# A change to a kernel

A Trainium2 kernel in Tile. Each change is traced through the code before it is run; then its result is given, and at the end why.

## The inputs

From the reference program:

~~~python
D_MODEL = 1024
BATCH = 1
SEQ = 2048
DEPTH = 1
HEAD_DIM = 64
ATTN_WIDTH = D_MODEL // 2
CONV_WIDTH = D_MODEL // 4
POOL_WIDTH = D_MODEL // 4
MIX_WIDTH = ATTN_WIDTH + CONV_WIDTH + POOL_WIDTH
N_Q_HEADS = ATTN_WIDTH // HEAD_DIM
N_KV_HEADS = 2
KV_WIDTH = N_KV_HEADS * HEAD_DIM
CONV_K = 3
POOL_WINDOWS = (2, 4, 8, 16)
POOL_GROUP = POOL_WIDTH // len(POOL_WINDOWS)
IN_WIDTH = ATTN_WIDTH + 2 * KV_WIDTH + 3 * CONV_WIDTH + POOL_WIDTH
D_FF = 4 * D_MODEL
WINDOW = 128
BLOCK = 128
N_BUCKETS = 32
MAX_DISTANCE = 128
EPS = 1e-6
NEG = -1e30
kernel_name = "hymba_style_conv_swa_pool_hybrid"
_drawn_inputs = setup_inputs
def setup_inputs(seed: int = 0) -> dict:
    key = jax.random.key(seed)
    ks = jax.random.split(key, 14)
    f32 = jnp.float32
    nrm = lambda k, shape, s: jax.random.normal(k, shape, f32) * s
    return {
        "x": nrm(ks[0], (BATCH, SEQ, D_MODEL), 1.0),
        "norm1": 1.0 + nrm(ks[1], (DEPTH, D_MODEL), 0.02),
        "w_in": nrm(ks[2], (DEPTH, D_MODEL, IN_WIDTH), D_MODEL ** -0.5),
        "conv_w": nrm(ks[3], (DEPTH, CONV_K, CONV_WIDTH), CONV_K ** -0.5),
        "sinks": nrm(ks[4], (DEPTH, N_Q_HEADS), 0.5),
        "pool_w": nrm(ks[5], (DEPTH, len(POOL_WINDOWS), POOL_GROUP, POOL_GROUP), POOL_GROUP ** -0.5),
        "pool_scale": 1.0 + nrm(ks[6], (DEPTH, POOL_WIDTH), 0.02),
        "w_out": nrm(ks[7], (DEPTH, MIX_WIDTH, D_MODEL), MIX_WIDTH ** -0.5),
        "norm2": 1.0 + nrm(ks[8], (DEPTH, D_MODEL), 0.02),
        "w1": nrm(ks[9], (DEPTH, D_MODEL, D_FF), D_MODEL ** -0.5),
        "w2": nrm(ks[10], (DEPTH, D_FF, D_MODEL), D_FF ** -0.5),
        "rel_bias": nrm(ks[11], (N_BUCKETS, N_Q_HEADS), 0.2),
        "final_norm": 1.0 + nrm(ks[12], (D_MODEL,), 0.02),
    }
def setup_inputs(seed=0):
    import zlib
    import numpy as np
    out = dict(_drawn_inputs(seed))
    spreads = {}
    factors = {'norm1': 3.039,
     'sinks': 64.0,
     'pool_scale': 30.387,
     'norm2': 13.27,
     'rel_bias': 3.468,
     'final_norm': 8.313}
    for name, (base, spread) in spreads.items():
        noise = np.random.default_rng([zlib.crc32(name.encode()), seed]).standard_normal(out[name].shape)
        drawn = base * np.exp(spread * noise) if base else spread * noise
        out[name] = __import__('jax').numpy.asarray(drawn.astype(out[name].dtype))
    for name, factor in factors.items():
        out[name] = (out[name] * factor).astype(out[name].dtype)
    return out
~~~

## The kernel

This version passes the check below.

~~~python
import math
from contextlib import ExitStack
import numpy as np
import concourse.bass as bass
import concourse.tile as tile
from concourse import mybir
from concourse._compat import with_exitstack
from concourse.masks import make_identity
F32 = mybir.dt.float32
F32R = mybir.dt.float32r
I32 = mybir.dt.int32
AF = mybir.ActivationFunctionType
ALU = mybir.AluOpType
AX = mybir.AxisListType
PSUM = bass.MemoryType.PSUM
DRAM = bass.MemoryType.DRAM
P = 128
D = 1024
KC = D // P
S = 2048
T = 512
NB = S // T
HD = 64
NH = 8
NKV = 2
DFF = 4096
NBUCKET = 32
MAXDIST = 128
WINDOW = 128
EPS = 1e-6
NEG = -1e30
POOL_WINDOWS = (2, 4, 8, 16)
ELEN = 384
PG1, PG2, PGF = 0, 8, 16
PCW = 24
PPS = 30
PIW = 32
PIC = 34
PSK = PIC + 32
NPAR = PSK + NH
IN_ORDER = (4, 5, 0, 1, 12, 13, 2, 3, 8, 10, 6, 9, 11, 7)
HALF = S // 2
NBK = HALF // T
FCH = 8
FPC = DFF // FCH // P
def f32(ap):
    return ap.bitcast(F32)
@with_exitstack
def tile_trunk(
    ctx: ExitStack,
    tc: tile.TileContext,
    xT: bass.AP,
    win: bass.AP,
    wout: bass.AP,
    w1: bass.AP,
    w2: bass.AP,
    par: bass.AP,
    rel: bass.AP,
    oneh: bass.AP,
    pw: bass.AP,
    outT: bass.AP,
):
    nc = tc.nc
    pe, act, dve, gp, sp = nc.tensor, nc.scalar, nc.vector, nc.gpsimd, nc.sync
    cst = ctx.enter_context(tc.tile_pool(name="cst", bufs=1, side="left"))
    wp = ctx.enter_context(tc.tile_pool(name="wp", bufs=2, side="left"))
    dr = ctx.enter_context(tc.tile_pool(name="dr", bufs=1, space=DRAM))
    def opened(name, **kw):
        st = ExitStack()
        return st.enter_context(tc.tile_pool(name=name, reuse_waits="tile", **kw)), st
    seq = []
    for b in range(NB):
        seq += [win[c] for c in IN_ORDER]
        seq += [wout[c] for c in range(KC)]
    for h in range(2):
        for c in range(FCH):
            seq.append(w1[c * FPC])
            if c:
                seq += [w2[c - 1, i] for i in range(4)]
            seq += [w1[c * FPC + f] for f in range(1, FPC)]
        seq += [w2[FCH - 1, i] for i in range(4)]
    raws, parts = [], []
    SPLIT_LEAD = 2
    pH = None
    def w_load():
        i = len(raws)
        if i < len(seq):
            t = wp.tile([P, D], F32, tag="raw", name=f"wr{i}", bufs=2)
            sp.dma_start(t, seq[i])
            raws.append(t)
    def w_split(eng=gp):
        i = len(parts)
        r = raws[i].rearrange("p (k c) -> p k c", k=KC)
        if i < len(seq) - 1:
            hi = wp.tile([P, KC, P], F32R, tag="whi", name=f"wh{i}", bufs=3)
            lo = wp.tile([P, KC, P], F32R, tag="wlo", name=f"wl{i}", bufs=3)
            act.copy(hi, r)
            eng.tensor_tensor(out=lo, in0=r, in1=f32(hi), op=ALU.subtract)
            parts.append(([hi[:, m] for m in range(KC)], [lo[:, m] for m in range(KC)]))
            return
        his, los = [], []
        for d in range(2):
            hi = pH.tile([P, FPC, P], F32R, tag=f"hh0_{d}", name=f"wh{i}_{d}")
            lo = pH.tile([P, FPC, P], F32R, tag=f"hl0_{d}", name=f"wl{i}_{d}")
            rd = r[:, d * FPC : (d + 1) * FPC]
            act.copy(hi, rd)
            eng.tensor_tensor(out=lo, in0=rd, in1=f32(hi), op=ALU.subtract)
            his += [hi[:, m] for m in range(FPC)]
            los += [lo[:, m] for m in range(FPC)]
        parts.append((his, los))
    used = [0]
    late = []
    def w_next(ahead=SPLIT_LEAD):
        i = used[0]
        used[0] += 1
        while len(parts) <= min(i + ahead, len(seq) - 1):
            while len(raws) <= min(len(parts) + 1, len(seq) - 1):
                w_load()
            w_split()
        flush()
        return parts[i]
    def flush():
        while late:
            late.pop(0)()
    def mm3(ps, hi, lo, xh, xl, first, last):
        pe.matmul(ps, hi, xh, start=first, stop=False)
        pe.matmul(ps, hi, xl, start=False, stop=False)
        pe.matmul(ps, lo, xh, start=False, stop=last)
    prm = cst.tile([P, NPAR], F32, name="prm")
    ident = cst.tile([P, P], F32, name="ident")
    ones = cst.tile([P, 1], F32, name="ones")
    rstd2 = cst.tile([P, S // P], F32, name="rstd2")
    x1s = [[dr.tile([P, T], F32, name=f"x1s_{b}_{k}") for k in range(KC)] for b in range(NB)]
    esc = dr.tile([NH, P, ELEN], F32, name="esc")
    pA, sA = opened("pA", bufs=1, side="right")
    pB, sB = opened("pB", bufs=1, side="left")
    ps_mm, s1 = opened("ps_mm", bufs=3, space=PSUM)
    ps_sc, s2 = opened("ps_sc", bufs=1, space=PSUM)
    ps_tr, s3 = opened("ps_tr", bufs=2, space=PSUM)
    ps_av, s4 = opened("ps_av", bufs=1, space=PSUM)
    def tmp(name):
        return pB.tile([P, T], F32, tag="tmp", name=name, bufs=4)
    def rstd_of(accs, r, psp, tag, name):
        n = accs[0].shape[-1] // P
        ps = psp.tile([P, T], F32, tag=tag, name=f"pst_{name}")
        for j in range(n):
            for m, acc in enumerate(accs):
                pe.matmul(
                    ps[:, j : j + 1], acc[:, j * P : (j + 1) * P], ones, start=(m == 0), stop=(m == len(accs) - 1)
                )
        v = cst.tile([P, 4], F32, tag="nv", name=f"nv_{name}", bufs=2)[:, :n]
        y = cst.tile([P, 4], F32, tag="ny", name=f"ny_{name}", bufs=2)[:, :n]
        t = cst.tile([P, 4], F32, tag="nt", name=f"nt_{name}", bufs=2)[:, :n]
        dve.tensor_scalar(out=v, in0=ps[:, :n], scalar1=EPS, scalar2=None, op0=ALU.add)
        dve.tensor_scalar(
            out=y.bitcast(I32), in0=v.bitcast(I32), scalar1=-0.5, scalar2=1597463007.0,
            op0=ALU.mult, op1=ALU.add,
        )
        dve.tensor_scalar(out=v, in0=v, scalar1=-0.5, scalar2=None, op0=ALU.mult)
        for it in range(3):
            dve.tensor_tensor(out=t, in0=y, in1=y, op=ALU.mult)
            dve.tensor_tensor(out=t, in0=t, in1=v, op=ALU.mult)
            dve.scalar_tensor_tensor(
                out=(r if it == 2 else y), in0=t, scalar=1.5, in1=y, op0=ALU.add, op1=ALU.mult
            )
    def bcast(r, out, psp, tag, name):
        n = r.shape[-1]
        ps = psp.tile([P, T], F32, tag=tag, name=f"pbc_{name}")
        for j in range(n):
            pe.matmul(ps[:, j * P : (j + 1) * P], r[:, j : j + 1].to_broadcast([P, P]), ident, start=True, stop=True)
        if out is None:
            return ps[:, : n * P]
        act.copy(out, ps[:, : n * P])
        return out
    xr, xhl, rbs, nacc = {}, {}, {}, {}
    def norm_load(b, k):
        t = pA.tile([P, T], F32, tag="xr", name=f"xr{b}_{k}", bufs=KC)
        sp.dma_start(t, xT[k * P : (k + 1) * P, b * T : (b + 1) * T])
        xr[b, k] = t
    def norm_square(b, k, eng):
        if k == 0:
            nacc[b] = pB.tile([P, T], F32, tag="acc", name=f"acc{b}")
            act.activation(nacc[b], xr[b, k], AF.Square)
            return
        sq = tmp(f"sq{b}_{k}")
        act.activation(sq, xr[b, k], AF.Square)
        eng.tensor_tensor(out=nacc[b], in0=nacc[b], in1=sq, op=ALU.add)
    nr = {}
    def norm_rstd(b):
        nr[b] = cst.tile([P, 4], F32, tag="nr", name=f"r1_{b}", bufs=2)
        rstd_of([nacc[b]], nr[b], ps_tr, "tr", f"n1_{b}")
    def norm_bcast(b):
        rbs[b] = pB.tile([P, T], F32, tag="rb", name=f"rb{b}")
        bcast(nr[b], rbs[b], ps_tr, "tr", f"n1_{b}")
    def norm_apply(b, k):
        if k == 0:
            xhl[b] = (
                pA.tile([P, KC, T], F32R, tag="xh", name=f"xh{b}"), pA.tile([P, KC, T], F32R, tag="xl", name=f"xl{b}")
            )
        xh, xl = xhl[b]
        g = prm[:, PG1 + k : PG1 + k + 1]
        if b == 0:
            act.activation(xh[:, k], xr[b, k], AF.Copy, scale=g)
            dve.scalar_tensor_tensor(
                out=xl[:, k], in0=xr[b, k], scalar=g, in1=f32(xh[:, k]), op0=ALU.mult, op1=ALU.subtract
            )
            return
        hf = tmp(f"hf{b}_{k}")
        dve.scalar_tensor_tensor(out=hf, in0=xr[b, k], scalar=g, in1=rbs[b], op0=ALU.mult, op1=ALU.mult)
        act.copy(xh[:, k], hf)
        dve.tensor_tensor(out=xl[:, k], in0=hf, in1=f32(xh[:, k]), op=ALU.subtract)
    dve.memset(ones, 1.0 / D)
    warm = cst.tile([P, 1], F32, name="warm")
    act.dma_start(prm, par)
    act.activation(warm, ones, AF.Exp)
    for k in range(KC):
        norm_load(0, k)
        if k in (0, 2, 4):
            w_load()
    make_identity(nc, ident)
    for k in range(KC + 2):
        if k < KC:
            norm_apply(0, k)
        if k in (0, 2, 4):
            w_split(dve)
        if k >= 2:
            norm_square(0, k - 2, gp)
    bias = pA.tile([P, NH, 2 * P], F32, name="bias")
    def build_bias():
        oh = pA.tile([P, ELEN], F32, tag="pth", name="oh", bufs=3)
        rl = pA.tile([P, NH], F32, name="rl")
        gp.memset(oh, 0.0)
        gp.memset(rl, 1.0)
        sp.dma_start(oh[0 : NBUCKET + 1], oneh)
        sp.dma_start(rl[0:NBUCKET], rel)
        ps = ps_tr.tile([P, T], F32, tag="tr", name="pse")
        pe.matmul(ps[:NH, :ELEN], rl, oh, start=True, stop=True)
        e = tmp("e8")
        act.copy(e[:NH, :ELEN], ps[:NH, :ELEN])
        sp.dma_start(esc[:], e[:NH, :ELEN].unsqueeze(1).to_broadcast([NH, P, ELEN]))
        full = esc[:]
        skew = bass.AP(full.tensor, full.offset + P - 1, [[ELEN - 1, P], [P * ELEN, NH], [1, 2 * P]])
        sp.dma_start(bias, skew)
    pwh = cst.tile([P, 2, P], F32R, name="pwh")
    pwl = cst.tile([P, 2, P], F32R, name="pwl")
    pwr = pA.tile([P, 2, P], F32, tag="ptl", name="pwr", bufs=3)
    gp.memset(pwr, 0.0)
    def load_pw():
        for g in range(4):
            o = (g % 2) * 64
            sp.dma_start(pwr[o : o + 64, g // 2, o : o + 64], pw[g])
    def build_pw():
        act.copy(pwh, pwr)
        dve.tensor_tensor(out=pwl, in0=pwr, in1=f32(pwh), op=ALU.subtract)
    Kd = pA.tile([P, 4, P + T], F32R, name="Kd")
    VV = pA.tile([P, 5, NKV, P], F32R, name="VV")
    uu = pB.tile([P, 2, 2 + T], F32, name="uu")
    pp = pB.tile([P, 2, 16 + T], F32, name="pp")
    mxh = pB.tile([P, KC, T], F32R, name="mxh")
    mxl = pB.tile([P, KC, T], F32R, name="mxl")
    gp.memset(uu[:, :, 0:2], 0.0)
    gp.memset(pp[:, :, 0:16], 0.0)
    first = {}
    def start_first(tiles):
        ws = [w_next(0) for _ in tiles]
        xh, xl = xhl[0]
        pss = [ps_mm.tile([P, T], F32, tag="mm", name=f"pj0_{i}") for i in tiles]
        for step in range(KC + 2 * len(tiles) - 2):
            for n, ((hi, lo), ps) in enumerate(zip(ws, pss)):
                k = step - 2 * n
                if 0 <= k < KC:
                    mm3(ps, hi[k], lo[k], xh[:, k], xl[:, k], k == 0, k == KC - 1)
        first.update(zip(tiles, pss))
    def proj(b, i, mid=None, bank=None):
        if b == 0 and i in first:
            ps = first[i]
        else:
            hi, lo = w_next()
            xh, xl = xhl[b]
            ps = ps_mm.tile([P, T], F32, tag="mm", name=f"pj{b}_{i}") if bank is None else bank
            for k in range(KC):
                if k == KC // 2 and mid:
                    mid()
                mm3(ps, hi[k], lo[k], xh[:, k], xl[:, k], k == 0, k == KC - 1)
        return ps
    def scaled(b, i, ps):
        if b:
            return ps
        z = pB.tile([P, T], F32, tag="xo", name=f"z{i}", bufs=2)
        dve.tensor_tensor(out=z, in0=ps, in1=rbs[0], op=ALU.mult)
        return z
    def do_k(b, ps):
        if b:
            gp.tensor_copy(Kd[:, :, 0:P], f32(Kd[:, :, T : T + P]))
        for g in range(NKV):
            o = g * 64
            act.copy(Kd[o : o + 64, 2 * g, P:], ps[o : o + 64])
            dve.tensor_tensor(
                out=Kd[o : o + 64, 2 * g + 1, P:], in0=ps[o : o + 64], in1=f32(Kd[o : o + 64, 2 * g, P:]),
                op=ALU.subtract,
            )
            z = 64 - o
            late.append(
                lambda o=o, z=z, g=g: sp.dma_start(
                    f32(Kd[z : z + 64, 2 * g : 2 * g + 2, P:]), f32(Kd[o : o + 64, 2 * g : 2 * g + 2, P:])
                )
            )
    def do_v(b, ps):
        vt = ps
        if b:
            vt = tmp(f"vt{b}")
            act.copy(vt, ps)
            gp.tensor_copy(VV[:, 0], f32(VV[:, 4]))
        pt = ps_tr.tile([P, T], F32, tag="tr", name=f"pvt{b}")
        for j in range(4):
            pe.transpose(pt[:, j * P : (j + 1) * P], vt[:, j * P : (j + 1) * P], ident)
        pt = pt.rearrange("p (j g d) -> p j g d", j=4, g=NKV)
        for g in range(NKV):
            hi, lo = VV[:, 1:5, g, g * HD : (g + 1) * HD], VV[:, 1:5, g, (1 - g) * HD : (2 - g) * HD]
            act.copy(hi, pt[:, :, g])
            dve.tensor_tensor(out=lo, in0=pt[:, :, g], in1=f32(hi), op=ALU.subtract)
    Q = {}
    def do_q(b, i, ps):
        q = pA.tile([P, 2, T], F32R, tag=f"q{i}", name=f"q{b}_{i}")
        ql = tmp(f"ql{b}_{i}")
        for a in range(2):
            o = a * 64
            act.copy(q[o : o + 64, a], ps[o : o + 64])
            dve.tensor_tensor(
                out=ql[o : o + 64].bitcast(F32R), in0=ps[o : o + 64], in1=f32(q[o : o + 64, a]), op=ALU.subtract
            )
            z = 64 - o
            late.append(lambda o=o, z=z, a=a: sp.dma_start(f32(q[z : z + 64, a]), ql[o : o + 64]))
        Q[b, i] = q
    def att_scores(b, j, g):
        k0 = P if (b == 0 and j == 0) else 0
        n = 2 * P - k0
        sc = ps_sc.tile([P, 4, 2 * P], F32, tag="sc", name=f"sc{b}_{j}_{g}")
        for m in range(4):
            q = Q[b, 2 * g + m // 2]
            w = q[:, m % 2, j * P : (j + 1) * P]
            c = j * P + k0
            pe.matmul(sc[:, m, k0:], w, Kd[:, 2 * g, c : c + n], start=True, stop=False)
            pe.matmul(sc[:, m, k0:], w, Kd[:, 2 * g + 1, c : c + n], start=False, stop=True)
        s = pA.tile([P, 4, 2 * P + 1], F32, tag="s", name=f"s{b}_{j}_{g}", bufs=2)
        gp.tensor_copy(s[:, :, 2 * P], prm[:, PSK + 4 * g : PSK + 4 * g + 4])
        dve.scalar_tensor_tensor(
            out=s[:, :, k0 : 2 * P], in0=sc[:, :, k0:], scalar=1.0 / math.sqrt(HD),
            in1=bias[:, 4 * g : 4 * g + 4, k0:], op0=ALU.mult, op1=ALU.add,
        )
        nm = cst.tile([P, 4], F32, tag="nm", name=f"nm{b}_{j}_{g}", bufs=2)
        den = cst.tile([P, 4], F32, tag="den", name=f"den{b}_{j}_{g}", bufs=2)
        rd = cst.tile([P, 4], F32, tag="rd", name=f"rd{b}_{j}_{g}", bufs=2)
        dve.tensor_reduce(out=nm, in_=s[:, :, k0:], op=ALU.max, axis=AX.X, negate=True)
        for m in range(4):
            act.activation(
                s[:, m, k0:], s[:, m, k0:], AF.Exp, bias=nm[:, m : m + 1], accum_out=den[:, m : m + 1]
            )
        dve.reciprocal(out=rd, in_=den)
        dve.tensor_tensor(
            out=s[:, :, k0 : 2 * P], in0=s[:, :, k0 : 2 * P], in1=rd.unsqueeze(2).to_broadcast([P, 4, n]), op=ALU.mult
        )
        return b, j, g, s
    def att_trans(b, j, g, s):
        pts = []
        for kh in range(1 if (b == 0 and j == 0) else 0, 2):
            ps = ps_tr.tile([P, T], F32, tag="tr", name=f"pt{b}_{j}_{g}_{kh}")
            for m in range(4):
                pe.transpose(ps[:, m * P : (m + 1) * P], s[:, m, kh * P : (kh + 1) * P], ident)
            ph = pA.tile([P, T], F32R, tag="pth", name=f"pth{b}_{j}_{g}_{kh}", bufs=3)
            pl = pA.tile([P, T], F32R, tag="ptl", name=f"ptl{b}_{j}_{g}_{kh}", bufs=3)
            act.copy(ph, ps)
            dve.tensor_tensor(out=pl, in0=ps, in1=f32(ph), op=ALU.subtract)
            pts.append((kh, ph, pl))
        return b, j, g, pts
    def att_av(b, j, g, pts):
        av = ps_av.tile([P, T], F32, tag="av", name=f"av{b}_{j}_{g}")
        for n, (kh, ph, pl) in enumerate(pts):
            pe.matmul(av, VV[:, j + kh, g], ph, start=(n == 0), stop=False)
            pe.matmul(av, VV[:, j + kh, g], pl, start=False, stop=(n == len(pts) - 1))
        return b, j, g, av
    def att_out(b, j, g, av, eng):
        rows, other = slice(g * HD, (g + 1) * HD), slice((1 - g) * HD, (2 - g) * HD)
        o = tmp(f"ao{b}_{j}_{g}")[rows]
        act.copy(o, av[other])
        dve.tensor_tensor(out=o, in0=av[rows], in1=o, op=ALU.add)
        o = o.rearrange("p (m q) -> p m q", m=4)
        hi = mxh[rows, 0:4, j * P : (j + 1) * P]
        lo = mxl[rows, 0:4, j * P : (j + 1) * P]
        act.copy(hi, o)
        eng.tensor_tensor(out=lo, in0=o, in1=f32(hi), op=ALU.subtract)
    ct = {}
    def do_C(b, i, ps):
        ct[i] = tmp(f"ct{b}_{i}")
        act.copy(ct[i], ps)
    def do_hc(b, i, ps):
        if b:
            gp.tensor_copy(uu[:, i, 0:2], uu[:, i, T : T + 2])
        dve.tensor_tensor(out=uu[:, i, 2:], in0=ps, in1=ct[i], op=ALU.mult)
        y = pB.tile([P, T], F32, tag="cy", name=f"cy{b}_{i}", bufs=1)
        w = [prm[:, PCW + 3 * i + n : PCW + 3 * i + n + 1] for n in range(3)]
        act.activation(y, uu[:, i, 2 : 2 + T], AF.Copy, scale=w[2])
        for n in (1, 0):
            dve.scalar_tensor_tensor(
                out=y, in0=uu[:, i, n : n + T], scalar=w[n], in1=y, op0=ALU.mult, op1=ALU.add
            )
        ct["y", i] = y
    def do_B(b, i, ps):
        o = tmp(f"bo{b}_{i}")
        dve.tensor_tensor(out=o, in0=ps, in1=ct["y", i], op=ALU.mult)
        act.copy(mxh[:, 4 + i], o)
        dve.tensor_tensor(out=mxl[:, 4 + i], in0=o, in1=f32(mxh[:, 4 + i]), op=ALU.subtract)
    def do_p(b, i, ps):
        if b:
            gp.tensor_copy(pp[:, i, 0:16], pp[:, i, T : T + 16])
        act.copy(pp[:, i, 16:], ps)
        x = pp[:, i]
        def add(o, src, rows, lo, sh, dst0=0):
            gp.tensor_tensor(
                out=o[rows, lo:], in0=src[rows, lo:], in1=src[rows, lo - sh : 16 + T - sh], op=ALU.add
            )
        a = pB.tile([P, 16 + T], F32, tag="ps0", name=f"ps0{b}_{i}", bufs=1)
        c = pB.tile([P, 16 + T], F32, tag="ps1", name=f"ps1{b}_{i}", bufs=1)
        up, dn, al = slice(0, 64), slice(64, 128), slice(0, 128)
        if i == 0:
            add(c, x, up, 16, 1)
            add(a, x, dn, 14, 1)
            add(c, a, dn, 16, 2)
        else:
            add(a, x, al, 2, 1)
            add(c, a, al, 4, 2)
            add(a, c, al, 8, 4)
            add(c, a, dn, 16, 8)
        ct["s", i] = ((up, c), (dn, c)) if i == 0 else ((up, a), (dn, c))
    def do_pool(b, i):
        o = tmp(f"po{b}_{i}")
        x = pp[:, i]
        for rows, c in ct["s", i]:
            dve.scalar_tensor_tensor(
                out=o[rows], in0=c[rows, 16:], scalar=prm[rows, PIW + i : PIW + i + 1], in1=x[rows, 16:],
                op0=ALU.mult, op1=ALU.subtract,
            )
            if b == 0:
                ic = prm[rows, PIC + 16 * i : PIC + 16 * i + 16]
                dve.tensor_tensor(out=o[rows, 0:16], in0=c[rows, 16:32], in1=ic, op=ALU.mult)
                dve.tensor_tensor(out=o[rows, 0:16], in0=o[rows, 0:16], in1=x[rows, 16:32], op=ALU.subtract)
        oh = tmp(f"poh{b}_{i}").bitcast(F32R)
        ol = tmp(f"pol{b}_{i}").bitcast(F32R)
        act.copy(oh, o)
        dve.tensor_tensor(out=ol, in0=o, in1=f32(oh), op=ALU.subtract)
        ct["p", i] = (oh, ol)
    def do_pmix(b, i):
        oh, ol = ct["p", i]
        ps = ps_tr.tile([P, T], F32, tag="tr", name=f"ppm{b}_{i}")
        mm3(ps, pwh[:, i], pwl[:, i], oh, ol, True, True)
        sc = prm[:, PPS + i : PPS + i + 1]
        act.activation(mxh[:, 6 + i], ps, AF.Copy, scale=sc)
        dve.scalar_tensor_tensor(
            out=mxl[:, 6 + i], in0=ps, scalar=sc, in1=f32(mxh[:, 6 + i]), op0=ALU.mult, op1=ALU.subtract
        )
    acc2 = {}
    def out_proj(b, c):
        hi, lo = w_next()
        xo = pB.tile([P, T], F32, tag="xo", name=f"xo{b}_{c}", bufs=2)
        sp.dma_start(xo, xT[c * P : (c + 1) * P, b * T : (b + 1) * T])
        ps = ps_mm.tile([P, T], F32, tag="mm", name=f"po{b}_{c}")
        for n, k in enumerate((6, 7, 4, 5, 0, 1, 2, 3)):
            mm3(ps, hi[k], lo[k], mxh[:, k], mxl[:, k], n == 0, n == KC - 1)
        dve.tensor_tensor(out=xo, in0=ps, in1=xo, op=ALU.add)
        late.append(lambda: sp.dma_start(x1s[b][c], xo))
        if c == 0:
            acc2[b] = cst.tile([P, T], F32, tag="acc2", name=f"acc2_{b}")
            act.activation(acc2[b], xo, AF.Square)
        else:
            sq = tmp(f"sr{b}_{c}")
            act.activation(sq, xo, AF.Square)
            gp.tensor_tensor(out=acc2[b], in0=acc2[b], in1=sq, op=ALU.add)
    rb2 = {}
    def norm2_bcast(h, n, psp, tag):
        b = h * NBK + n
        rb2[b] = pH.tile([P, T], F32, tag="rb", name=f"rb2_{b}", bufs=2)
        bcast(rstd2[:, 4 * b : 4 * b + 4], rb2[b], psp, tag, f"n2_{b}")
    hh, hl = {}, {}
    def norm2_apply(h, k, n):
        b = h * NBK + n
        xx = pH.tile([P, T], F32, tag="xx", name=f"xx{b}_{k}", bufs=3)
        sp.dma_start(xx, x1s[b][k])
        hf = pH.tile([P, T], F32, tag="hf", name=f"hg{b}_{k}", bufs=2)
        dve.scalar_tensor_tensor(
            out=hf, in0=xx, scalar=prm[:, PG2 + k : PG2 + k + 1], in1=rb2[b], op0=ALU.mult, op1=ALU.mult
        )
        a = pH.tile([P, T], F32R, tag=f"hh{k}_{n}", name=f"hh{b}_{k}")
        l = pH.tile([P, T], F32R, tag=f"hl{k}_{n}", name=f"hl{b}_{k}")
        act.copy(a, hf)
        dve.tensor_tensor(out=l, in0=hf, in1=f32(a), op=ALU.subtract)
        hh[h, k, n], hl[h, k, n] = a, l
    units = [(j, g) for g in range(NKV) for j in range(4)]
    evac = {4: do_k, 5: do_v}
    for i in range(4):
        evac[i] = lambda b, ps, i=i: do_q(b, i, ps)
    for i in range(2):
        evac[6 + i] = lambda b, ps, i=i: do_B(b, i, ps)
        evac[8 + i] = lambda b, ps, i=i: do_C(b, i, ps)
        evac[10 + i] = lambda b, ps, i=i: do_hc(b, i, ps)
        evac[12 + i] = lambda b, ps, i=i: do_p(b, i, ps)
    NPRE = 4
    for b in range(NB):
        if b == 0:
            start_first(IN_ORDER[:3])
            load_pw()
            norm_rstd(0)
            build_bias()
            bank = ps_sc.tile([P, 2, T], F32, tag="sc", name="pj0_q")
            first[IN_ORDER[3]] = proj(0, IN_ORDER[3], bank=bank[:, 0])
            norm_bcast(0)
            build_pw()
        for i in IN_ORDER[:NPRE]:
            ps = proj(b, i)
            evac[i](b, scaled(b, i, ps))
        if b:
            rstd_of([acc2[b - 1]], rstd2[:, 4 * b - 4 : 4 * b], ps_tr, "tr", f"n2_{b - 1}")
        st1, st2 = {}, {}
        for n, i in enumerate(IN_ORDER[NPRE:]):
            if n < KC and b + 1 < NB:
                norm_load(b + 1, n)
            def mid(n=n):
                if n >= 2:
                    st2[n] = att_trans(*st1.pop(n - 2))
            ps = proj(b, i, mid)
            if n >= 2:
                av = att_av(*st2.pop(n))
            if n == 9:
                att_out(*av, dve)
            evac[i](b, scaled(b, i, ps))
            if 2 <= n < 9:
                att_out(*av, gp)
            if n < 8:
                st1[n] = att_scores(b, *units[n])
            if n == 2:
                do_pool(b, 0)
            elif n == 4:
                do_pool(b, 1)
                do_pmix(b, 0)
            elif n == 6:
                do_pmix(b, 1)
            if n >= 2 and b + 1 < NB:
                norm_square(b + 1, n - 2, gp)
        if b + 1 == NB:
            sA.close()
            pH, sH = opened("pH", bufs=1, side="right")
        for c in range(KC):
            if b + 1 < NB:
                if c == 2:
                    norm_rstd(b + 1)
                elif c == 3:
                    norm_bcast(b + 1)
                if c > 3:
                    for k in range(2 * c - 8, 2 * c - 6):
                        norm_apply(b + 1, k)
            else:
                if c == 0:
                    norm2_bcast(0, 0, ps_tr, "tr")
                    norm2_bcast(0, 1, ps_tr, "tr")
                norm2_apply(0, c, 0)
                norm2_apply(0, c, 1)
            out_proj(b, c)
    flush()
    for st in (sB, s4, s3, s2, s1):
        st.close()
    pY, sY = opened("pY", bufs=1, side="left")
    ps1, t1 = opened("ps1", bufs=2, space=PSUM)
    ps2, t2 = opened("ps2", bufs=2, space=PSUM)
    def tm2(name):
        return pY.tile([P, T], F32, tag="tm", name=name, bufs=5)
    hid = {}
    both = range(NBK)
    def mlp1(h, c, f):
        hi, lo = w_next()
        ps = [ps1.tile([P, T], F32, tag=f"a{n}", name=f"m{h}_{c}_{f}_{n}") for n in range(NBK)]
        for k in range(KC):
            for n in range(NBK):
                mm3(ps[n], hi[k], lo[k], hh[h, k, n], hl[h, k, n], k == 0, k == KC - 1)
        th = pY.tile([P, HALF], F32R, tag="th", name=f"th{h}_{c}_{f}", bufs=5)
        tl = pY.tile([P, HALF], F32R, tag="tl", name=f"tl{h}_{c}_{f}", bufs=5)
        for n in range(NBK):
            o = slice(n * T, (n + 1) * T)
            r = tm2(f"r{h}_{c}_{f}_{n}")
            act.activation(r, ps[n], AF.Relu)
            dve.tensor_tensor(out=r, in0=r, in1=r, op=ALU.mult)
            act.copy(th[:, o], r)
            dve.tensor_tensor(out=tl[:, o], in0=r, in1=f32(th[:, o]), op=ALU.subtract)
        hid[c, f] = (th, tl)
    def mlp2(h, c, y, after=lambda k: None):
        for i in range(4):
            hi, lo = w_next()
            for d in range(2):
                k = 2 * i + d
                ps = [ps2.tile([P, T], F32, tag=f"b{n}", name=f"o{h}_{c}_{k}_{n}") for n in both]
                for f in range(FPC):
                    th, tl = hid[c, f]
                    m = d * FPC + f
                    for n in both:
                        o = slice(n * T, (n + 1) * T)
                        mm3(ps[n], hi[m], lo[m], th[:, o], tl[:, o], f == 0, f == FPC - 1)
                for n in both:
                    dve.tensor_tensor(out=y[k, n], in0=ps[n], in1=y[k, n], op=ALU.add)
                after(k)
    def mlp2_last(c, ws, t0, w, y, after):
        n, off, o = t0 // T, t0 % T, slice(t0, t0 + w)
        for k in range(KC):
            hi, lo = ws[k // 2]
            ps = ps2.tile([P, T], F32, tag=f"b{n}", name=f"ol{t0}_{k}")[:, :w]
            for f in range(FPC):
                th, tl = hid[c, f]
                m = k % 2 * FPC + f
                mm3(ps, hi[m], lo[m], th[:, o], tl[:, o], f == 0, f == FPC - 1)
            yk = y[k, n][:, off : off + w]
            dve.tensor_tensor(out=yk, in0=ps, in1=yk, op=ALU.add)
            after(k)
    acc3, r3, rb3 = {}, {}, {}
    def final_square(t0, w, k, y):
        n, o = t0 % HALF // T, t0 % T
        yk = y[k, n][:, o : o + w]
        if k == 0:
            a = pY.tile([P, T], F32, tag="acc", name=f"acc3_{t0}", bufs=2)[:, :w]
            act.activation(a, yk, AF.Square)
            acc3[t0] = [a]
            return
        sq = tm2(f"sf{t0}_{k}")[:, :w]
        act.activation(sq, yk, AF.Square)
        if k < KC - 1:
            a = acc3[t0][0]
            gp.tensor_tensor(out=a, in0=a, in1=sq, op=ALU.add)
        else:
            acc3[t0].append(sq)
    def final_rstd(t0, w):
        r3[t0] = cst.tile([P, 4], F32, tag="nr3", name=f"r3_{t0}", bufs=2)[:, : w // P]
        rstd_of(acc3[t0], r3[t0], ps2, f"b{t0 // T % 2}", f"n3_{t0}")
    def final_bcast(t0, w, copy=True):
        out = pY.tile([P, T], F32, tag="rb", name=f"rb3_{t0}", bufs=2)[:, :w] if copy else None
        rb3[t0] = bcast(r3[t0], out, ps2, f"b{t0 // T % 2}", f"n3_{t0}")
    def final_apply(t0, w, k, y, m=1):
        n, off = t0 % HALF // T, t0 % T
        o = tm2(f"of{t0}_{k}")[:, : m * w].rearrange("p (m w) -> p m w", m=m)
        for j in range(m):
            dve.scalar_tensor_tensor(
                out=o[:, j], in0=y[k + j, n][:, off : off + w], scalar=prm[:, PGF + k + j : PGF + k + j + 1],
                in1=rb3[t0], op0=ALU.mult, op1=ALU.mult,
            )
        dst = outT[k * P : (k + m) * P, t0 : t0 + w].rearrange("(m p) w -> p m w", p=P)
        sp.dma_start(dst, o)
    def y_load(h, k, n):
        t = pY.tile([P, T], F32, tag=f"y{k}_{n}", name=f"y{h}_{k}_{n}")
        sp.dma_start(t, x1s[h * NBK + n][k])
        return t
    y0 = {(k, n): y_load(0, k, n) for k in range(KC) for n in both}
    y1 = {}
    for c in range(FCH):
        mlp1(0, c, 0)
        if c:
            mlp2(0, c - 1, y0)
        for f in range(1, FPC):
            mlp1(0, c, f)
            if c == 0 and f == 1:
                b = NB - 1
                rstd_of([acc2[b]], rstd2[:, 4 * b : 4 * b + 4], ps2, "b0", f"n2_{b}")
    for n in both:
        norm2_bcast(1, n, ps2, f"b{n}")
    def between(k):
        for n in both:
            final_square(n * T, T, k, y0)
            norm2_apply(1, k, n)
    mlp2(0, FCH - 1, y0, between)
    todo = [(k, n) for n in both for k in range(KC)]
    for c in range(FCH):
        mlp1(1, c, 0)
        if c == 0:
            for n in both:
                final_rstd(n * T, T)
        else:
            mlp2(1, c - 1, y1)
        for f in range(1, FPC):
            if c == 0:
                if f == 1:
                    for n in both:
                        final_bcast(n * T, T)
                for k, n in todo[(f - 1) * 6 : f * 6]:
                    final_apply(n * T, T, k, y0)
                    y1[k, n] = y_load(1, k, n)
            mlp1(1, c, f)
    ws = [w_next(0) for _ in range(4)]
    groups = [(0, T), (T, T // 2), (T + T // 2, T // 2)]
    for m, (t0, w) in enumerate(groups):
        def after(k, m=m, t0=t0, w=w):
            final_square(HALF + t0, w, k, y1)
            if m:
                p0, pw_ = groups[m - 1]
                p0 += HALF
                if k == 1:
                    final_rstd(p0, pw_)
                elif k == 3:
                    final_bcast(p0, pw_)
                elif k > 3:
                    for kk in range(2 * k - 8, 2 * k - 6, T // pw_):
                        final_apply(p0, pw_, kk, y1, T // pw_)
        mlp2_last(FCH - 1, ws, t0, w, y1, after)
    p0, pw_ = HALF + groups[-1][0], groups[-1][1]
    final_rstd(p0, pw_)
    final_bcast(p0, pw_, copy=False)
    for k in range(0, KC, 2):
        final_apply(p0, pw_, k, y1, 2)
    for st in (t2, t1, sY, sH):
        st.close()
def _one_hot():
    oh = np.zeros((NBUCKET + 1, ELEN), np.float32)
    half = NBUCKET // 2
    for n in range(ELEN):
        dist = 2 * P - 1 - n
        if 0 <= dist < WINDOW:
            d = dist
            if dist >= half:
                d = half + int(math.log(dist / half) / math.log(MAXDIST / half) * (NBUCKET - half))
            oh[min(d, NBUCKET - 1), n] = 1.0
        else:
            oh[NBUCKET, n] = NEG
    return oh
def _params(norm1, norm2, final_norm, conv_w, pool_scale, sinks):
    par = np.zeros((P, NPAR), np.float32)
    for col, g in ((PG1, norm1[0]), (PG2, norm2[0]), (PGF, final_norm)):
        par[:, col : col + KC] = g.reshape(KC, P).T
    par[:, PCW : PCW + 6] = conv_w[0].reshape(3, 2, P).transpose(2, 1, 0).reshape(P, 6)
    par[:, PPS : PPS + 2] = pool_scale[0].reshape(2, P).T
    par[:, PSK : PSK + NH] = sinks[0]
    for i in range(2):
        for a in range(2):
            w = POOL_WINDOWS[2 * i + a]
            rows = slice(64 * a, 64 * a + 64)
            par[rows, PIW + i] = 1.0 / w
            par[rows, PIC + 16 * i : PIC + 16 * i + 16] = 1.0 / np.minimum(np.arange(16) + 1, w)
    return par
def _col_tiles(w):
    r, c = w.shape
    return w.reshape(r // P, P, c // P, P).transpose(2, 1, 0, 3).reshape(c // P, P, r)
_OUT = ("out_0_dram", (D, S), "float32")
def kernel(**inputs):
    import concourse.bacc as _bacc
    from concourse.bass_utils import run_bass_kernel_spmd as _run
    a = {k: np.asarray(v) for k, v in inputs.items()}
    w2 = a["w2"][0].reshape(FCH, FPC, P, 4, 2, P).transpose(0, 3, 2, 4, 1, 5)
    wo = a["w_out"][0]
    wo = np.concatenate([wo[: NH * HD].reshape(NKV, NH // NKV, HD, D).transpose(1, 0, 2, 3).reshape(-1, D), wo[NH * HD :]])
    host = {
        "xT": a["x"][0].T,
        "win": _col_tiles(a["w_in"][0]),
        "wout": _col_tiles(wo),
        "w1": _col_tiles(a["w1"][0]),
        "w2": w2.reshape(FCH, 4, P, D),
        "par": _params(a["norm1"], a["norm2"], a["final_norm"], a["conv_w"], a["pool_scale"], a["sinks"]),
        "rel": a["rel_bias"],
        "oneh": _one_hot(),
        "pw": a["pool_w"][0],
    }
    nc = _bacc.Bacc("TRN2", target_bir_lowering=False, num_devices=1)
    arrays, args = {}, []
    for name, v in host.items():
        v = np.ascontiguousarray(v)
        arrays[f"in_{name}_dram"] = v
        args.append(nc.dram_tensor(f"in_{name}_dram", v.shape, mybir.dt.from_np(v.dtype), kind="ExternalInput").ap())
    args.append(nc.dram_tensor(_OUT[0], _OUT[1], F32, kind="ExternalOutput").ap())
    with tile.TileContext(nc, schedule_with_timeline_sim=True) as tc:
        tile_trunk(tc, *args)
    r = _run(nc, [arrays], core_ids=[0])
    return np.ascontiguousarray(r.results[0][_OUT[0]].T)[None]
~~~

## The check

Each version is built for the chip and then run in the instruction-level simulator with its race detector on. The run must end, and the outputs must be finite and agree with the reference within bounds. A version can fail by a data race, a semaphore race, a deadlock, NaN or inf, wrong values, a read of memory that it has not written, or a refusal by the build. The simulator fills memory that was never written with NaN and refuses most reads of bytes that still belong to an earlier tile. Tile gives a tile its slot at its first write; tiles of one tag take their slots in the order in which the code first writes them, while other ready work may be reordered; a deadlock over slots is found when the kernel is built. The race detector takes semaphore waits and drains, with what follows from them, as order. Queue order serves between TensorE's matmuls and transposes, except in the row-tile case below; on another engine it does not order a compute instruction's write after an earlier compute instruction's read, whatever the distance. It also counts as data races, when nothing orders them, two engines on one PSUM bank and 32-partition quadrant, reads included; two matmuls from different row tiles of one tiling mode into one bank and quadrant; and two Pool instructions in which different Q7 cores both read or both write the same 16 partitions, the cores being counted from each operand's start partition. A wait on an engine's compute instruction covers its earlier compute instructions. Most reads of SBUF or PSUM bytes last written under another tensor's name are refused, padding included.

## Change 1, to the kernel above

~~~diff
--- before.py
+++ after.py
@@ -38,7 +38,7 @@
 PIC = 34
 PSK = PIC + 32
 NPAR = PSK + NH
-IN_ORDER = (4, 5, 0, 1, 12, 13, 2, 3, 8, 10, 6, 9, 11, 7)
+IN_ORDER = (4, 0, 1, 5, 2, 3, 12, 13, 8, 10, 6, 9, 11, 7)
 HALF = S // 2
 NBK = HALF // T
 FCH = 8
@@ -409,7 +409,7 @@
         o = tmp(f"bo{b}_{i}")
         dve.tensor_tensor(out=o, in0=ps, in1=ct["y", i], op=ALU.mult)
         act.copy(mxh[:, 4 + i], o)
-        dve.tensor_tensor(out=mxl[:, 4 + i], in0=o, in1=f32(mxh[:, 4 + i]), op=ALU.subtract)
+        gp.tensor_tensor(out=mxl[:, 4 + i], in0=o, in1=f32(mxh[:, 4 + i]), op=ALU.subtract)
     def do_p(b, i, ps):
         if b:
             gp.tensor_copy(pp[:, i, 0:16], pp[:, i, T : T + 16])
@@ -447,7 +447,7 @@
         oh = tmp(f"poh{b}_{i}").bitcast(F32R)
         ol = tmp(f"pol{b}_{i}").bitcast(F32R)
         act.copy(oh, o)
-        dve.tensor_tensor(out=ol, in0=o, in1=f32(oh), op=ALU.subtract)
+        gp.tensor_tensor(out=ol, in0=o, in1=f32(oh), op=ALU.subtract)
         ct["p", i] = (oh, ol)
     def do_pmix(b, i):
         oh, ol = ct["p", i]
@@ -503,7 +503,7 @@
         evac[8 + i] = lambda b, ps, i=i: do_C(b, i, ps)
         evac[10 + i] = lambda b, ps, i=i: do_hc(b, i, ps)
         evac[12 + i] = lambda b, ps, i=i: do_p(b, i, ps)
-    NPRE = 4
+    NPRE = 3
     for b in range(NB):
         if b == 0:
             start_first(IN_ORDER[:3])
@@ -524,26 +524,24 @@
             if n < KC and b + 1 < NB:
                 norm_load(b + 1, n)
             def mid(n=n):
-                if n >= 2:
+                if 2 <= n < 10:
                     st2[n] = att_trans(*st1.pop(n - 2))
             ps = proj(b, i, mid)
-            if n >= 2:
+            if 2 <= n < 10:
                 av = att_av(*st2.pop(n))
-            if n == 9:
-                att_out(*av, dve)
             evac[i](b, scaled(b, i, ps))
-            if 2 <= n < 9:
+            if 2 <= n < 10:
                 att_out(*av, gp)
             if n < 8:
                 st1[n] = att_scores(b, *units[n])
-            if n == 2:
+            if n == 5:
                 do_pool(b, 0)
-            elif n == 4:
+            elif n == 7:
                 do_pool(b, 1)
                 do_pmix(b, 0)
-            elif n == 6:
+            elif n == 9:
                 do_pmix(b, 1)
-            if n >= 2 and b + 1 < NB:
+            if 2 <= n < 10 and b + 1 < NB:
                 norm_square(b + 1, n - 2, gp)
         if b + 1 == NB:
             sA.close()
~~~

### Trace

1. The diff, hunk by hunk.
 - `IN_ORDER` becomes `(4, 0, 1, 5, 2, 3, 12, 13, 8, 10, 6, 9, 11, 7)`. It alters the order of `seq`, the three tiles of `start_first` and the tile that goes into `bank`.
 - `do_B` makes `mxl[:, 4 + i]` on `gp` from `o` and `mxh`.
 - `do_pool` makes `ol` (tag `tmp`) on `gp`.
 - `NPRE` goes from 4 to 3, so the second loop has 11 trips, n = 0..10.
 - Guards become `2 <= n < 10`; the separate `att_out(*av, dve)` goes; `do_pool` and `do_pmix` move to n = 5, 7, 9. This touches tags `tmp`, `tr`, `av`, `ps0`, `ps1`.

2. Weight order. `seq += [win[c] for c in IN_ORDER]` and the two loops over `IN_ORDER` use the same tuple. For b = 0, `start_first` consumes parts 0, 1, 2 (tiles 4, 0, 1) and the explicit `proj(0, IN_ORDER[3], bank=bank[:, 0])` consumes part 3 (tile 5). The next `w_next` returns part 4, and the first tile not in `first` is 2, which is `seq[4]`. The weights match.

3. The new trip table. The second loop is n=0: 5, n=1: 2, n=2: 3, n=3: 12, n=4: 13, n=5: 8, n=6: 10, n=7: 6, n=8: 9, n=9: 11, n=10: 7. Units 0..3 have g = 0 and use Q 0 and 1; units 4..7 have g = 1 and use Q 2 and 3, which are evacuated at n = 1 and 2. V is evacuated at n = 0 and first read by `att_av` at n = 2. `st1` has keys 0..7, popped at n = 2..9, so the guard n < 10 is exact and n = 10 pops nothing.

4. Who flushes the deferred copies? `do_k` and `do_q` write only half of each operand directly. `act.copy(q[o : o + 64, a], ps[o : o + 64])` fills rows 0..63 of slice a = 0 and rows 64..127 of slice a = 1. The other rows come from `late.append(lambda ...: sp.dma_start(f32(q[z : z + 64, a]), ql[o : o + 64]))`. For K, `Kd[o : o + 64, 2 * g ...]` is written directly and `Kd[z : z + 64, 2 * g : 2 * g + 2, P:]` by a deferred DMA. These lambdas run in `flush()`, which is called from `w_next` and once after the block loop.

5. b = 0 by hand. Trips of `IN_ORDER[:3]`: tile 4 is in `first`, so `proj` takes `ps = first[i]` with no `w_next`; `do_k` appends two lambdas. Tiles 0 and 1 are in `first` too; each `do_q` appends two. `late` now has six entries and nothing has run. Then n = 0, i = 5: `if b == 0 and i in first` is true, because tile 5 was put there by `first[IN_ORDER[3]] = proj(...)`. Again no `w_next`, hence no `flush()`. `mid` is not called on this branch either. `do_v` runs, and then `if n < 8: st1[n] = att_scores(b, *units[n])` with unit (0, 0).

6. What does that `att_scores(0, 0, 0)` read? k0 = 128, n = 128, c = 128. With m = 0, `w = q[:, 0, 0:128]` takes all 128 partitions of `Q[0, 0]`, and `Kd[:, 0, 128:256]` takes all 128 partitions of Kd. Rows 64..127 of `q[:, 0]` and rows 64..127 of `Kd[:, 0]` have no write before this point in the trace. Could anything else have filled them? There is no memset of `Kd` or of the `q` tiles; `pA` is the first pool on the right side, so no earlier tile lay there. The only writers are the six lambdas, which are issued at n = 1 when `proj(0, 2)` calls `w_next`. Tile draws dependencies from the order in which the code traces instructions, so the later DMA is ordered after the matmul as a write after a read, not before it. The old order had i = 12 at n = 0, outside `first`, so its `w_next` flushed before the scores; the change removes exactly that call.

7. Consequence: the matmul consumes 64 never-written partitions in both operands, which the simulator holds as NaN. The contraction runs over all 128 rows, so the score tile, its exp and the attention output of block 0 would be NaN as well. No schedule avoids it.

8. The `bank` tile, tag `sc`, bufs=1. For n = 0, `scaled(0, 5, ps)` reads `bank[:, 0]` into `z` before `att_scores` first writes the next `sc` tile, and the slot waits on that read. `do_v` then transposes `z` from SBUF. This closes on `z = pB.tile(... tag="xo" ...)`.

9. Later blocks. For b > 0, `proj(b, 5)` at n = 0 takes the else branch and `w_next` flushes K, Q0 and Q1 ahead of the scores. Q2 is flushed at n = 2 and Q3 at n = 3, before unit 4 at n = 4. Only block 0 has the fault.

10. GpSimd operands. In `do_B`, `o` is a `tmp` tile and `mxh`, `mxl` lie in `pB`, all SBUF; the inputs and output of `do_pool`'s `ol` are also SBUF. No PSUM operand reaches `gp`, which the Trainium skill's PSUM page forbids. Both start at partition 0, so each core keeps to its own 16 partitions.

11. Slots of `tmp` (4). At n = 7, `poh0` and `pol0` are live while `po1`, `poh1`, `pol1` want slots: five in all. `pol1` needs the release made by `do_pmix(b, 0)`, traced after it. That matmul needs only `poh0`, `pol0`, `pwh`, `pwl` and a `tr` slot whose earlier holders do not need `pol1`, so it can be scheduled first. At n = 8, `poh1`, `pol1` and `ct1` are held and one slot rotates through `ao` and `sq`; `do_hc` at n = 9 frees `ct1`. Similarly `ps1` of pool 0 is held until n = 5 while `do_p(b, 1)` at n = 4 wants it; `do_pool(b, 0)` does not read the new one and can go first. No cycle is seen.

12. Weighing. The fault of step 6 is certain on every schedule: at b = 0, n = 0 the scores matmul reads halves of `Kd` and `Q` that are filled only by copies still in `late`. The build has no evident objection, and no race arises since Tile orders the later DMAs after the read. NaN would follow downstream, but the unwritten read is met first. The forecast is a failure by a read of memory that was never written, with NaN on the way as the alternative description.

Verdict before the run: it reads memory that it has not written, or goes out of bounds (chance of passing: 3 in 100).

### Result

The version read memory that it had not written, or went out of bounds.

~~~text
RuntimeError: Attempt to read data for sbuf tensor q0_0_388 (id: 68) accessed memory that's partially uninitialized
~~~

## Trying a fix

Step 6 found this: `q0_0` in the message is `Q[0, 0]`, partially uninitialized because its crossed halves still wait in `late` at `att_scores(0, 0, 0)`. A `flush()` after the `NPRE` loop fills both `Q` and `Kd` before the first scores and keeps the new order.

~~~diff
--- before.py
+++ after.py
@@ -520,4 +520,5 @@
         if b:
             rstd_of([acc2[b - 1]], rstd2[:, 4 * b - 4 : 4 * b], ps_tr, "tr", f"n2_{b - 1}")
+        flush()
         st1, st2 = {}, {}
         for n, i in enumerate(IN_ORDER[NPRE:]):
~~~

All six deferred copies are now traced before the scores of block 0, so those matmuls wait for them; Q 2 and 3 are flushed by `w_next` before unit 4. No tile is added, and the `ql` slots are released earlier. The remaining risk is a fault hidden so far: the four `tmp` slots at n = 7, the single `ps1` slot at n = 4, or the work moved to `gp`. Each looks closed by hand, so a pass is likely. Chance of passing: 86 in 100.

The patched version passed the check.

The run confirms that the copies traced ahead of the block 0 scores remove the unwritten read, and that no second fault stood behind it; the patched version was not run on a chip. The patch cures the fault. It gives up no part of the change: in later blocks it only traces the Q1 copies one `w_next()` sooner. A `flush()` at the head of `att_scores` would serve as well.

## Why change 1 failed

The deciding rule comes from the code: a copy in `late` exists for Tile only once `flush()` traces it, and dependencies follow trace order, so a copy traced after a read cannot supply it. Before the change, tile 12 stood at n = 0, outside `first`, and its `w_next()` flushed before the scores. A chip would be harmed too: by the code, each score matmul of unit (0, 0) would read 64 rows of leftover SBUF data in each operand (not run).

The trace in hindsight. Steps 5 and 6 decided it, and both hold.

Step 7 is false in "the attention output of block 0": the flush at n = 1 precedes `att_scores(0, 1, 0)`, so only unit (0, 0) reads the gap, which is four heads of the first 128 queries.

Step 9 is false in "`w_next` flushes K, Q0 and Q1" at n = 0. For b > 0, K is flushed by `proj(b, 0)`, Q0 by `proj(b, 1)`, and only Q1 at n = 0.

The slot doubts of step 11 rested on assumed reordering. The patched version has the same slots and was built, so they cause no deadlock; the `gp` moves of step 10 passed with it.

To carry over. When a reorder changes which tiles take a shortcut past a helper that also flushes deferred writes, list the queued writes at each first read and find the call that issues them before it.
